# A change to a kernel

A Trainium2 kernel in raw Bass. Each change is traced through the code before it is run; then its result is given, and at the end why.

## The inputs

From the reference program:

~~~python
D_MODEL = 1024
BATCH = 1
SEQ = 512
DEPTH = 1
MEM_LEN = 256
EPS = 1e-6
S5_WIDTH = 512
S5_GROUP = 16
S5_GROUPS = S5_WIDTH // S5_GROUP
S5_STATE = 64
SGU_WIDTH = 1024
SGU_HEADS = 8
SGU_HEAD_DIM = SGU_WIDTH // SGU_HEADS
CHUNK = 128
XATTN_HEADS = 4
XATTN_HEAD_DIM = D_MODEL // XATTN_HEADS
D_FF = ((8 * D_MODEL // 3 + 255) // 256) * 256
OFF_U = S5_WIDTH
OFF_V = OFF_U + SGU_WIDTH
OFF_GA = OFF_V + SGU_WIDTH
OFF_GB = OFF_GA + D_MODEL
IN_COLS = OFF_GB + D_MODEL
DEPTH_2 = 2
HEAD_DIM = 64
BLOCK = 128
ROPE_THETA = 10000.0
FOX_HEADS = 8
DSA_HEADS = 8
IDX_HEADS = 4
IDX_DIM = 64
DSA_TOPK_MAX = 256
RET_HEADS = 8
SWA_Q_HEADS = 8
SWA_KV_HEADS = 2
SWA_WINDOW = 128
N_BRANCH = 4
BRANCH_WIDTH = 8 * HEAD_DIM
D_FF_2 = 2816
CONV_WIDTH = 3
N_IN = sum(COL_SIZES)
_drawn_inputs = setup_inputs
def setup_inputs(seed=0):
    out = dict(first_inputs(seed))
    for name, value in second_inputs(seed + 1).items():
        if name != "x":
            out[name + "_2"] = value
    return out
def setup_inputs(seed=0):
    import zlib
    import numpy as np
    out = dict(_drawn_inputs(seed))
    spreads = {}
    factors = {'s5_lam_re': 64.0,
     'sgu_ln_g': 6.073,
     'sgu_ln_b': 6.312,
     'sgu_bias': 3.577,
     'xattn_norm_g': 8.0,
     'mem_norm_g': 6.455,
     'forget_bias_2': 31.544,
     'ret_norm_2': 5.306,
     'attn_sinks_2': 59.47,
     'conv_b_2': 4.88,
     'final_norm_2': 7.737,
     'ffn_norm_g': 6.608,
     'ffn_norm_2': 3.678}
    for name, (base, spread) in spreads.items():
        noise = np.random.default_rng([zlib.crc32(name.encode()), seed]).standard_normal(out[name].shape)
        drawn = base * np.exp(spread * noise) if base else spread * noise
        out[name] = __import__('jax').numpy.asarray(drawn.astype(out[name].dtype))
    for name, factor in factors.items():
        out[name] = (out[name] * factor).astype(out[name].dtype)
    return out
~~~

## The kernel

This version passes the check below. Parts that the changes do not touch are left out, as marked.

~~~python
from contextlib import ExitStack
import numpy as np
import concourse.bass as bass
from concourse import mybir
ALU = mybir.AluOpType
ACT = mybir.ActivationFunctionType
F32 = mybir.dt.float32
F32R = mybir.dt.float32r
AXX = mybir.AxisListType.X
P = 128
T = 512
NB = T // P
D = 1024
KD = D // P
# ... lines 15 to 19 left out
H = 8
HD = 64
# ... lines 22 to 37 left out
MF, MW, MVB, MVD, MIX2 = 0, 8, 12, 76, 204
SLOTS = 8
ARENA = 27776
SPLITS = 4
# ... lines 42 to 55 left out
PRIMED = 1
class Ring:
    def __init__(self):
        self.slot, self.split, self.before, self.landed, self.units = {}, {}, {}, {}, {}
        self.room, self.split_room = {}, {}
        at = before = 0
        pieces, owner, split_owner = [0] * SLOTS, [0] * SLOTS, [0] * SPLITS
        stages = [("a", 0, pad_units(FIRST))] + [("b", l, pad_units(LAYER)) for l in range(LAYERS)]
        for stage, l, parts in stages:
            for part in parts:
                reps, body = (part[1], part[2]) if part[0] == "loop" else (1, part)
# ... lines 67 to 94 left out
              "xo0", "xo1", "ss_ff", (5, ["upa", "upb"]), "upc", "dn0", "dn1", "ss_fin"]
JOBS_LAYER = ["vecs", "ss_at", "mix1", "mix2", "ix1", "ix2", "ix3", "qB", "qA", "kA", "lf", "vA",
              "ft", "fb0", "fb1", "tA", "tB", "qC", "kC", "vC", "qD", "gC", "tC", "tD",
# ... lines 98 to 103 stand in the diff
        seq, count = 0, [0, 0]
        for stage, l, jobs in [("a", 0, JOBS_FIRST)] + [("b", l, JOBS_LAYER) for l in range(LAYERS)] + [
                ("c", 0, JOBS_LAST)]:
            for job in jobs:
                reps, body = job if isinstance(job, tuple) else (1, [job])
                for i in range(reps):
# ... lines 110 to 115 left out
    def nth(self, name, l=0, i=0):
        v = self.before[(name, 0, 0)]
        for reg, other in ((l, (1, 0)), (i, (0, 1))):
            if (name,) + other in self.before:
                v = v + reg * (self.before[(name,) + other] - self.before[(name, 0, 0)])
        return v
# ... lines 122 to 160 left out
W_AT, W_FF, W_RET, W_CB, W_C2, W_C0, W_C1 = 0, 8, 16, 20, 64, 108, 152
W_ROWS1, W_ROWS2 = 108, 88
def two_blocks(nc, I, out):
    ring, jobs = Ring(), Jobs()
    ds = bass.ds
    with ExitStack() as ctx:
        def sb(name, *shape):
            return ctx.enter_context(nc.sbuf_tensor(name, [P, *shape], F32))
# ... lines 169 to 172 left out
        S = Signals()
# ... lines 174 to 176 left out
        drained = [S["half0_drained"], S["half1_drained"]]
        ps = [ctx.enter_context(nc.psum_tensor(f"half{h}", [P, 4 * T], F32)) for h in range(2)]
# ... lines 179 to 185 left out
        C, at = {}, 0
# ... lines 187 to 191 left out
        vec = sb("vec", W_ROWS1 + W_ROWS2)
        vec0 = sb("vec0", V_ROWS)
        rms = sb("rms", T)
        qz = sb("qz", 2, T)
# ... lines 196 to 198 left out
        with nc.sbuf_tensor("arena", [P, ARENA], F32) as arena:
# ... lines 200 to 209 left out
        def banks(h, n=4, w=T):
            return ps[h][:, 0:n * T].rearrange("p (a b) -> p a b", b=T)[:, :, 0:w]
# ... lines 212 to 243 left out
        Q, K, V = A(0, NB, T), A(2048, NB, T), A(4096, NB, T)
        qB, gC, qD = A(6144, NB, T), K, Q
        mix1, mix2 = A(8192, NB, T), A(10240, NB, MIX2)
        kBB, kII, kDD = A(11056, T), A(11568, T), A(4096, 2, T)
        selb = A(12080, 1280)
        logit = A(13360, 2, 1280)
        probT = A(15920, 1280)
        fb, part = A(17200, H, T), A(17200, NB, T)
        otm = A(21296, NB, T)
        yAH, yAL, yBH, yBL = R(23344, NB, T), R(25392, NB, T), R(6144, NB, T), R(11056, NB, T)
        yCH, yCL, yDH, yDL = R(19248, NB, T), R(2048, NB, T), R(0, NB, T), R(4096, NB, T)
# ... lines 255 to 265 left out
        causal = [(0, 0, 128, 896, 0), (1, 0, 256, 1024, 128), (2, 0, 384, 512, 384), (3, 0, 512, 0, 768)]
        window = [(0, 0, 128, 896, 0), (1, 0, 256, 1024, 128), (2, 128, 256, 512, 384), (3, 256, 256, 0, 640)]
        forward = [(0, 512, 0, 0), (1, 384, 512, 512), (2, 256, 1024, 896), (3, 128, 896, 1152)]
        def turned_blocks(blocks):
            return [(j, b, k0, at) for j in range(NB) for b, k0, n, _, at in blocks if k0 <= j * P < k0 + n]
        def nth_head(br, l):
            return l * (4 * H) + ("fox", "dsa", "ret", "swa").index(br) * H
        def nth_soft(br, l):
            return l * (3 * H) + ("fox", "dsa", "swa").index(br) * H
        def done(eng, name, l=0, i=0):
            eng.wait_ge(weights_used, ring.at(ring.before, name, ring.units[name] - 1, l, i) + 1)
        def plain(eng):
# ... lines 278 to 284 stand in the diff
                    assert ring.at(table, name, u, 0, reps) == ring.at(table, after, u, 0, 0)
        def lin(w, r0, c0):
            return lambda u: [(slice(0, 512), w[ds(r0 + u * P, P), ds(c0, 512)])]
        block = ctx.enter_context(nc.Block())
        @block.sync
        def _(sp):
            sp.dma_start(x_in, I["x"].rearrange("(b p) d -> p b d", p=P)).then_inc(S["x_loaded"], 16)
            def load(name, pieces, l=0, i=0):
                for u in range(ring.units[name]):
# ... lines 294 to 298 left out
                    for cols, src in pieces(u):
                        sp.dma_start(slot[:, s, cols], src).then_inc(landed[s], 16)
# ... lines 301 to 327 left out
            with sp.Fori(0, LAYERS) as l:
                r = l * D
                sp.wait_ge(S["vecs_turned"], 1)
                sp.wait_ge(S["merged_b"], PRIMED + l * 6)
                seen = S["layer_vecs_loaded"]
                for at, n, key in ((W_AT, 8, "attn_norm_2"), (W_FF, 8, "ffn_norm_2"), (W_RET, 4, "ret_norm_2"), (W_CB, 44, "conv_b_2")):
                    sp.dma_start(vrow[at:at + n, 0, :], I[key][ds(l, 1), :].rearrange("o (r p) -> (o r) p", p=P)).then_inc(seen, 16)
                taps = I["conv_w_2"]
                sp.dma_start(vrow[W_C2:W_C2 + 44, 0, :], taps[ds(l * 3 + 2, 1), :].rearrange("o (r p) -> (o r) p", p=P)).then_inc(seen, 16)
                sp.dma_start(vrow[0:88, 1, :], taps[ds(l * 3, 2), :].rearrange("o (r p) -> (o r) p", p=P)).then_inc(seen, 16)
                sp.dma_start(sink[:, :], I["attn_sinks_2"][ds(l, 1), :].to_broadcast([P, H])).then_inc(seen, 16)
                sp.dma_start(fbias[0:H, :], I["forget_bias_2"][ds(l, 1), :].rearrange("o h -> h o")).then_inc(seen, 16)
                def cols(*pieces):
# ... lines 341 to 374 left out
        def _(pe):
            def fill(name, l=0, i=0):
                h, n = jobs.half[name], jobs.nth(name, l, i)
                if not isinstance(n, int) or n > 0:
                    pe.wait_ge(drained[h], n)
                return ps[h]
            def linear(name, act, l=0, i=0, n=T, tokens=None, cols=512, ready=None):
                o = fill(name, l, i)
                last = ring.units[name] - 1
                for k in range(last + 1):
# ... lines 385 to 388 left out
                    high, rest = act(k)
# ... lines 390 to 422 left out
            pe.sem_inc(S["s5_out"], PRIMED)
# ... lines 424 to 463 left out
            with pe.Fori(0, 2) as c:
# ... lines 465 to 475 left out
                def out_of_states(t):
                    e, d, j = t // 8, t % 8 // 4, t % 4
                    pe.wait_ge(S["s5_back_dve"], c * 16 + t + 1)
                    pe.wait_ge(S["s5_back_pool"], PRIMED + c * 16 + t + 1)
                    if t % 8 == 0:
                        pe.wait_ge(S["s5_y_read"], PRIMED + c * 2)
# ... lines 482 to 494 left out
            pe.wait_ge(S["s5_y_read"], PRIMED + 4)
# ... lines 496 to 578 left out
            with pe.Fori(0, LAYERS) as l:
# ... lines 580 to 587 left out
                pe.wait_ge(S["roped"], PRIMED + l * 5 + 1)
# ... lines 589 to 607 left out
                for b in range(NB):
                    if b == 0:
                        plain(pe)
# ... lines 611 to 613 left out
                for g in range(2):
                    o = fill(f"bfb{g}", l)
                    for h in range(4):
                        for n, part_of_sum in enumerate((fFH, fFL)):
# ... lines 618 to 632 stand in the diff
                    def head(i, p, last):
# ... lines 634 to 640 stand in the diff
                            scores(i + 1, p)
                        pe.wait_ge(S["heads_turned_read"], nth_soft(br, l) + h + 1)
                        pe.wait_ge(S["heads_out_read"], PRIMED + nth_head(br, l) + h)
# ... lines 644 to 654 stand in the diff
                    head(3, 0, True)
                    head(3, 1, True)
                    pe.wait_ge(S["heads_out_read"], PRIMED + nth_head(br, l) + H)
                def turn_out(name):
                    o = fill(name, l)
                    for c in range(NB):
                        for b in range(NB):
# ... lines 662 to 671 stand in the diff
                linear("bvC", stream, l, tokens=NB)
                for name in ("bqD", "bgC"):
                    pe.wait_ge(drained[jobs.half[name]], jobs.nth(name, l))
                pe.wait_ge(S["roped"], PRIMED + l * 5 + 4)
                read_out(pe, "bvC", l)
                def ret_scores(i, p):
                    h = i * 2 + p
                    pe.wait_ge(S["heads_staged"], nth_head("ret", l) + h + 1)
                    pe.wait_ge(S["heads_scores_read"], PRIMED + nth_head("ret", l) + h)
                    for j, n, at, _ in forward:
                        mm = pe.matmul(ps[0][:, at:at + n], qz[:, p, j * P:j * P + P],
                                       Q[:, ds(i, 1), j * P:T].rearrange("p a b -> p (a b)"), start=True, stop=True)
                    mm.then_inc(S["heads_scores"], 1)
                def ret_out(i, p):
                    h = i * 2 + p
                    pe.wait_ge(S["heads_scores_read"], PRIMED + nth_head("ret", l) + h + 1)
                    pe.wait_ge(S["heads_out_read"], PRIMED + nth_head("ret", l) + h)
                    for b in range(NB):
                        for j in range(b + 1):
                            at = forward[j][3] + (b - j) * P
                            mm = pe.matmul(ps[1][:, 3 * T + b * HD:3 * T + b * HD + HD], logit[:, p, at:at + P],
                                           V[:, j, ds(i * P + p * HD, HD)], start=(j == 0), stop=(j == b))
# ... lines 694 to 700 left out
                ret_scores(3, 1)
                ret_out(3, 0)
                ret_out(3, 1)
# ... lines 704 to 714 stand in the diff
                        linear(f"bgt{n}", stream, l, c)
                        if n == 2:
                            pe.wait_ge(S["yc_split"], l + 1)
                        linear(f"bbr{n}", split(high, rest), l, c)
                linear("bwo0", halves(merged_bH, merged_bL), l, ready=lambda k: (S[f"merged_b_split{k // 4}"], l + 1))
                linear("bwo1", halves(merged_bH, merged_bL), l)
                square_sum("bss_ff", l)
                with pe.Fori(0, 5) as i:
                    linear("bupa", stream, l, i, ready=normed("bss_ff", l))
# ... lines 724 to 736 left out
        def _(act):
# ... lines 738 to 748 left out
            def evac(dst, src, h, func=ACT.Copy, **kw):
                act.activation(dst, src, func, **kw).then_inc(drained[h], 1)
            def round_units(name, l, i, units, cols):
                for u in units:
                    s, p = ring.slot[(name, u)], ring.split[(name, u)]
                    act.wait_ge(landed[s], ring.at(ring.landed, name, u, l, i))
                    free = ring.at(ring.before, name, u, l, i) + ring.split_room[(name, u)]
                    if not isinstance(free, int) or free > 0:
                        act.wait_ge(weights_used, free)
                    act.activation(wH[:, p, 0:cols], slot[:, s, 0:cols], ACT.Copy).then_inc(weights_high, 1)
            def ahead(name, l=0, i=0, cols=512):
                round_units(name, l, i, range(SPLITS), cols)
            def others(name, l=0, i=0, cols=512):
                round_units(name, l, i, range(SPLITS, ring.units[name]), cols)
            def square_first(name, src):
                act.activation(squares(name), src, ACT.Square).then_inc(S["squared_first"], 1)
# ... lines 765 to 774 left out
            def round_norm(name, l=0):
                for k in range(KD):
                    act.wait_ge(S["normed_chunk"], split_chunks(name, l) + k + 1)
                    act.activation(nH[:, k, :], squares(name)[:, k, :], ACT.Copy).then_inc(S["normed_high"], 1)
# ... lines 779 to 798 left out
            R = [row[0:32, n, :] for n in range(24)]
# ... lines 800 to 806 left out
            act.activation(R[13], R[11], ACT.Sin, bias=half_pi[0:32, :], scale=-TWO_PI).then_inc(S["s5_circle"], 1)
# ... lines 808 to 829 left out
            with act.Fori(0, 2) as c:
                act.wait_ge(S["s5_out"], PRIMED + c * 16)
# ... lines 832 to 837 left out
                def turns(t):
# ... lines 839 to 841 left out
                    act.activation(whole[:, t % 2, :], rms[:, :], ACT.Identity, scale=rate, bias=rounder).then_inc(S["s5_turns"], 1)
                turns(0)
                turns(1)
                for t in range(16):
# ... lines 846 to 848 left out
                    if t >= 3:
                        act.wait_ge(S["s5_back_dve"], c * 16 + t - 2)
                        act.wait_ge(S["s5_back_pool"], PRIMED + c * 16 + t - 2)
# ... lines 852 to 858 left out
            act.wait_ge(S["s5_y_read"], PRIMED + 4)
            act.activation(uT, uT, ACT.Gelu_apprx_tanh).then_inc(S["s5_gelu"], 1)
            act.wait_ge(S["s5_gelu"], 1)
            act.activation(yH, uT, ACT.Copy).then_inc(S["ya_high"], 1)
# ... lines 863 to 867 left out
            act.activation(yH, uT, ACT.Copy).then_inc(S["ya_high"], 1)
# ... lines 869 to 884 left out
            act.activation(mH, mT, ACT.Copy).then_inc(S["mem_high"], 1)
# ... lines 886 to 890 left out
            with act.Fori(0, 2) as c:
# ... lines 892 to 894 left out
                for n, (key, then) in enumerate((("ga", "gb"), ("gb", None))):
                    done(act, "a" + key, 0, c)
                    act.wait_ge(drained[jobs.half["apa"]], jobs.nth("apa", 0, c) + (n - 1))
# ... lines 898 to 904 left out
            def round_merged(c, ready, merged, high, signal):
                act.wait_ge(*ready)
                act.activation(high[c], merged[:, 4 * c:4 * c + 4, :], ACT.Copy).then_inc(signal, 1)
# ... lines 908 to 942 left out
            def x_exp(h):
                act.wait_ge(S["x_max"], h + 1)
                p, half = h % 2, jobs.half[f"axs{h}"]
                for b in range(NB):
                    ins = act.activation(xp[:, p, b, :], ps[half][:, b * M:b * M + M], ACT.Exp, scale=float((D // 4) ** -0.5),
                                         bias=stat[:, 64 + 4 * p + b:65 + 4 * p + b], accum_out=stat[:, 72 + 4 * p + b:73 + 4 * p + b])
                ins.then_inc(drained[half], 1)
# ... lines 950 to 952 left out
            def x_outs(h):
                act.wait_ge(S["x_out"], h + 1)
                act.activation(xoH[:, 2 * h:2 * h + 2, :], banks(jobs.half[f"axv{h}"], n=2), ACT.Copy).then_inc(S["xo_high"], 1)
# ... lines 956 to 974 left out
            def round_ff(raw, g):
                act.activation(ffH[:, ds(g * 2, 2), :], raw, ACT.Copy).then_inc(S["ff_high"], 1)
# ... lines 977 to 979 left out
            def silu_a(name, p, i=0):
                done(act, name, 0, i)
                act.activation(sg_a[:, p, :, :], banks(jobs.half[name], n=2), ACT.Silu).then_inc(S["silu_a"], 1)
# ... lines 983 to 1004 left out
            with act.Fori(0, LAYERS) as l:
# ... lines 1006 to 1009 left out
                ahead("bmix1", l)
                root("bss_at", l)
                round_norm("bss_at", l)
                def rope_read(name, dst, turn_no):
                    done(act, name, l)
                    act.wait_ge(S["roped"], PRIMED + l * 5 + turn_no)
                    h = jobs.half[name]
                    act.activation(dst, banks(h), ACT.Copy)
                    for r in range(0, P, 32):
                        ins = act.activation(part[r:r + 32, :, :], banks(h)[r ^ 32:(r ^ 32) + 32, :, :], ACT.Copy)
# ... lines 1020 to 1027 stand in the diff
                evac(mix2, banks(h, w=MIX2), h)
                act.wait_ge(S["roped"], PRIMED + l * 5 + 1)
                for r in (0, HD):
                    act.activation(kBB[r:r + HD, :], mix1[0:HD, 2, :], ACT.Copy)
                    ins = act.activation(kII[r:r + HD, :], mix1[HD:P, 2, :], ACT.Copy)
                ins.then_inc(S["kk_copied"], 1)
                for b in range(1, NB):
                    act.wait_ge(S["index_dots"], l * 3 + b)
                    act.wait_ge(S["index_scored"], PRIMED + l * 3 + b - 1)
# ... lines 1037 to 1051 left out
                evac(fx[0:H, :], ps[h][0:H, 0:T], h, ACT.Identity, bias=fbias[0:H, :])
# ... lines 1053 to 1056 left out
                act.activation(fe[0:H, :], fe[0:H, :], ACT.Ln, bias=ones[0:H, 0:1]).then_inc(S["forget_log"], 1)
                others("bvA", l)
                ahead("bqC", l)
                done(act, "bvA", l)
                evac(V, banks(jobs.half["bvA"]), jobs.half["bvA"])
# ... lines 1062 to 1067 stand in the diff
                    evac(fb[:, 4 * g:4 * g + 4, :], banks(h), h)
# ... lines 1069 to 1075 stand in the diff
                            act.wait_ge(S["heads_inverse"], PRIMED + nth_soft(br, l) + h - 1)
                        act.wait_ge(S["heads_scores_read"], PRIMED + nth_head(br, l) + h + 1)
                        if sinks:
                            act.activation(stat[:, 88 + 4 * p:92 + 4 * p], stat[:, 64 + 4 * p:68 + 4 * p], ACT.Exp,
                                           bias=sink[:, ds(h, 1)])
                        for b, _, n, _, at in blocks:
                            ins = act.activation(logit[:, p, at:at + n], logit[:, p, at:at + n], ACT.Exp,
                                                 bias=stat[:, 64 + 4 * p + b:65 + 4 * p + b],
                                                 accum_out=stat[:, 72 + 4 * p + b:73 + 4 * p + b])
                        ins.then_inc(S["heads_probs"], 1)
                    n = len(turned_blocks(blocks)) * P
                    def head(i, p, last):
                        h = i * 2 + p
                        if not last:
# ... lines 1090 to 1096 stand in the diff
                            exps(i + 1, 0)
# ... lines 1098 to 1103 stand in the diff
                    head(3, 0, True)
                    head(3, 1, True)
                def turn_out(name, k, high):
                    act.wait_ge(S["y_turned"], l * 4 + k)
# ... lines 1108 to 1116 stand in the diff
                rope_read("bqC", Q, 2)
                others("bkC", l)
                ahead("bvC", l)
                rope_read("bkC", K, 3)
                others("bvC", l)
                ahead("bqD", l)
                done(act, "bvC", l)
                evac(V, banks(jobs.half["bvC"]), jobs.half["bvC"])
# ... lines 1125 to 1129 left out
                def ret_head(i, p, last):
                    h = i * 2 + p
                    if not last:
                        act.wait_ge(S["heads_scores"], nth_head("ret", l) + h + 1)
                        act.wait_ge(S["heads_scores_read"], PRIMED + nth_head("ret", l) + h + 1)
                        ret_stage(i + 1, p)
                    act.wait_ge(S["heads_out"], nth_head("ret", l) + h + 1)
                    act.activation(otm[:, :, ds(i * P + p * HD, HD)], ps[1][:, 3 * T:3 * T + NB * HD]
                                   .rearrange("p (b d) -> p b d", d=HD), ACT.Copy).then_inc(S["heads_out_read"], 1)
                act.wait_ge(S["roped"], PRIMED + l * 5 + 4)
# ... lines 1140 to 1149 left out
                act.activation(stat[:, 0:32], stat[:, 32:64], ACT.Sqrt, bias=eps, scale=1.0 / HD).then_inc(S["group_std"], 1)
                others("bqD", l)
                ahead("bgC", l)
                rope_read("bqD", qD, 4)
                for g in range(2):
                    for r in (0, HD):
                        ins = act.activation(kDD[r:r + HD, g, :], mix1[HD * g:HD * g + HD, 3, :], ACT.Copy)
                ins.then_inc(S["kk_copied"], 1)
# ... lines 1158 to 1172 stand in the diff
                        act.wait_ge(drained[jobs.half["bbr0"]], jobs.nth("bbr0", l, c) + (n - 1))
                        h = jobs.half[f"bgt{n}"]
# ... lines 1175 to 1182 stand in the diff
                square_half("bss_ff", l)
                others("bwo1", l)
                ahead("bupa", l)
# ... lines 1186 to 1188 left out
                def conv_last(name, g, p, i=0):
                    done(act, name, l, i)
# ... lines 1191 to 1231 left out
        def _(dve):
            link = Chain(dve, S["dve_step"])
            for name in ("heads_scores_read", "heads_out_read", "heads_inverse", "s5_y_read", "roped", "index_scored", "merged_b"):
                dve.sem_inc(S[name], PRIMED)
# ... lines 1236 to 1264 left out
            def rest(part, whole_value, high):
                return dve.tensor_tensor(part, whole_value, plainly(high), ALU.subtract)
# ... lines 1267 to 1272 left out
            def add_back(jobs_of, name, l=0, next_l=0):
# ... lines 1274 to 1276 left out
                dve.tensor_tensor(hT[:, 0:4, :], hT[:, 0:4, :], banks(h), ALU.add).then_inc(S["residual"], 1)
                dve.wait_ge(S["residual"], parts + 1)
                dve.sem_inc(drained[h], 1)
# ... lines 1280 to 1282 left out
                for k in range(4):
                    dve.tensor_tensor(hT[:, 4 + k, :], hT[:, 4 + k, :], banks(h)[:, k, :], ALU.add).then_inc(S["residual"], 1)
                dve.wait_ge(S["residual"], parts + 5)
                dve.sem_inc(drained[h], 1)
# ... lines 1287 to 1291 left out
            R = [row[0:32, n, :] for n in range(24)]
# ... lines 1293 to 1335 left out
            with dve.Fori(0, 2) as c:
# ... lines 1337 to 1341 left out
                def rotate(t):
                    dve.wait_ge(S["s5_driven"], c * 16 + t + 1)
                    dve.wait_ge(S["s5_trig"], c * 16 + t + 1)
                    dve.wait_ge(S["s5_out"], PRIMED + c * 16 + (t - 2 if t >= 3 else 0))
# ... lines 1346 to 1349 left out
                def scan(t):
                    p, d = t % 2, t % 8 // 4
                    dve.wait_ge(S["s5_z"], c * 16 + t + 1)
                    dve.wait_ge(S["s5_back_pool"], PRIMED + c * 16 + (t - 1 if t >= 2 else 0))
# ... lines 1354 to 1364 left out
                def output(e):
                    dve.wait_ge(S["s5_out"], PRIMED + c * 16 + 8 * e + 8)
# ... lines 1367 to 1382 left out
            rest(yL, uT, yH).then_inc(S["ya_split"], 1)
# ... lines 1384 to 1387 left out
            rest(yL, uT, yH).then_inc(S["ya_split"], 1)
# ... lines 1389 to 1405 left out
            rest(mL, mT, mH).then_inc(S["mem_split"], 1)
            read_out(dve, "azu0")
            read_out(dve, "azu1")
            for g in range(2):
# ... lines 1410 to 1415 left out
                ins.then_inc(drained[half], 1)
# ... lines 1417 to 1419 left out
            for g in range(2):
# ... lines 1421 to 1423 left out
                rest(zuL[:, half, :], zu[:, half, :], zuH[:, half, :]).then_inc(S["yb_split"], 1)
            dve.wait_ge(S["yb_split"], 2)
            with dve.Fori(0, 2) as c:
# ... lines 1427 to 1429 left out
                dve.tensor_tensor(merged_a[:, ds(c * 4, 4), :], banks(h), gate_a[0], ALU.mult).then_inc(drained[h], 1)
# ... lines 1431 to 1433 left out
                dve.tensor_tensor(gate_a[1], banks(h), gate_a[1], ALU.mult).then_inc(S["gated_a"], 1)
# ... lines 1435 to 1438 left out
                dve.sem_inc(drained[h], 1)
            dve.wait_ge(S["merged_a_high"], 2)
            rest(merged_aL[:, 4:8, :], merged_a[:, 4:8, :], merged_aH[1]).then_inc(S["merged_a_split1"], 1)
# ... lines 1442 to 1457 left out
            def x_rest(h):
                dve.wait_ge(S["xo_high"], h + 1)
                half, two = jobs.half[f"axv{h}"], slice(2 * h, 2 * h + 2)
                rest(xoL[:, two, :], banks(half, n=2), xoH[:, two, :]).then_inc(drained[half], 1)
# ... lines 1462 to 1473 left out
            def ff_rest(raw, g, n):
                dve.wait_ge(S["ff_high"], n + 1)
                rest(ffL[:, ds(g * 2, 2), :], raw, ffH[:, ds(g * 2, 2), :]).then_inc(S["ff_split"], 1)
            def gate_up(name, g, p, i=0):
                dve.wait_ge(S["silu_a"], g + 1)
                h = jobs.half[name]
                dve.tensor_tensor(ff_raw[:, p, :, :], sg_a[:, p, :, :], banks(h)[:, 2:4, :], ALU.mult).then_inc(drained[h], 1)
# ... lines 1481 to 1490 left out
            with dve.Fori(0, LAYERS) as l:
                read_out(dve, "bvecs", l)
                split_norm("bss_at", vec[:, W_AT:W_AT + KD], l)
                def rope(name, buf, n):
                    read_out(dve, name, l)
                    turned = Chain(dve, S["rope_step"], l * 10 + n * 2)
                    cos, sin = (C[x].unsqueeze(1).to_broadcast([P, NB, T]) for x in ("cos", "sin"))
                    turned(dve.tensor_tensor(buf, buf, cos, ALU.mult))
# ... lines 1499 to 1504 stand in the diff
                dve.tensor_scalar(wi, mix2[:, :, MW:MW + 4], float(4 ** -0.5 * 64 ** -0.5), None, ALU.mult)\
                   .then_inc(S["index_weights"], 1)
                dve.wait_ge(S["index_weights"], l + 1)
                steps = Chain(dve, S["index_step"], l * 12)
                for b in range(1, NB):
# ... lines 1510 to 1515 left out
                    dve.tensor_tensor(score[b], score[b], C["cmask"][:, T - n:T], ALU.add).then_inc(S["index_scored"], 1)
                assert steps.n == 12
                dve.wait_ge(S["index_scored"], PRIMED + l * 3 + 3)
                plain(dve)
                with dve.Fori(0, TOPK // 8) as r:
                    taken = Chain(dve, S["topk_step"], l * (6 * TOPK // 8) + r * 6)
                    best = [None] + [stat[:, 112 + 8 * (b - 1):120 + 8 * (b - 1)] for b in range(1, NB)]
                    for b in range(1, NB):
                        plain(dve)
                        taken(dve.max(best[b], score[b]))
                    for b in range(1, NB):
                        plain(dve)
                        taken(dve.match_replace(score[b], best[b], score[b], GONE))
                dve.tensor_copy(selb[:, 0:P], C["cmask"][:, T - P:T])
                for b in range(1, NB):
                    at = causal[b][4]
# ... lines 1532 to 1538 stand in the diff
                steps(dve.tensor_scalar(fx[0:H, :], fx[0:H, :], 0.0, None, ALU.min))
                steps(dve.tensor_tensor(fx[0:H, :], fx[0:H, :], fe[0:H, :], ALU.subtract))
                dve.tensor_tensor_scan(fF[0:H, :], ones[0:H, 0:1].to_broadcast([H, T]), fx[0:H, :], 0.0, ALU.mult, ALU.add)\
                   .then_inc(S["forget_sum"], 1)
                dve.wait_ge(S["forget_sum"], l + 1)
# ... lines 1544 to 1550 stand in the diff
                        biases = {b: bias(b, k0, n, to, h) for b, k0, n, _, to in blocks}
                        if br == "fox":
                            if not first:
                                dve.wait_ge(S["heads_turned"], nth_soft(br, l) + h - 1)
                            for b, k0, n, at, to in blocks:
                                ins = dve.scalar_tensor_tensor(out=logit[:, p, to:to + n], in0=biases[b], scalar=ftm[:, b, ds(h, 1)],
                                                               in1=fb[:, ds(h, 1), k0:k0 + n].rearrange("p a b -> p (a b)"),
                                                               op0=ALU.add, op1=ALU.subtract)
                                biases[b] = logit[:, p, to:to + n]
                            ins.then_inc(S["fox_biased"], 1)
                            dve.wait_ge(S["fox_biased"], l * H + h + 1)
# ... lines 1562 to 1568 stand in the diff
                        if sinks:
                            dve.tensor_scalar(mx, mx, sink[:, ds(h, 1)], None, ALU.max).then_inc(S["sink_max"], 1)
                            dve.wait_ge(S["sink_max"], l * H + h + 1)
                        dve.tensor_scalar(mx, mx, -1.0, None, ALU.mult).then_inc(S["heads_scores_read"], 1)
                    def head(i, p, last):
# ... lines 1574 to 1576 left out
                        dve.wait_ge(S["heads_out"], nth_head(br, l) + h + 1)
                        total = stat[:, 72 + 4 * p:76 + 4 * p]
                        if sinks:
                            dve.tensor_tensor(total, total, stat[:, 88 + 4 * p:92 + 4 * p], ALU.add).then_inc(S["sink_sum"], 1)
                            dve.wait_ge(S["sink_sum"], l * H + h + 1)
# ... lines 1582 to 1591 stand in the diff
                    head(3, 0, True)
                    head(3, 1, True)
                def y_rest(name, k, part, high):
                    dve.wait_ge(S["y_high"], l * 4 + k)
                    h = jobs.half[name]
                    rest(part, banks(h), high).then_inc(drained[h], 1)
                read_out(dve, "bft", l)
# ... lines 1599 to 1606 stand in the diff
                def ret_decayed(i, p):
                    h = i * 2 + p
                    dve.wait_ge(S["ret_decay"], l * H + h + 1)
                    dve.wait_ge(S["heads_scores"], nth_head("ret", l) + h + 1)
                    for j, n, at, to in forward:
                        ins = dve.tensor_tensor(logit[:, p, to:to + n], ps[0][:, at:at + n], decay[:, p, 0:n], ALU.mult)
                    ins.then_inc(S["heads_scores_read"], 1)
                plain(dve)
# ... lines 1615 to 1617 left out
                dve.wait_ge(S["heads_out_read"], PRIMED + nth_head("ret", l) + H)
                grouped = otm.rearrange("p b (h d) -> p (b h) d", d=HD)
# ... lines 1620 to 1622 left out
                steps(dve.tensor_scalar(mean, mean, 1.0 / HD, None, ALU.mult))
                dve.tensor_tensor(grouped, grouped, wide(mean, HD), ALU.subtract).then_inc(S["group_centred"], 1)
                dve.wait_ge(S["group_squared"], l + 1)
                dve.tensor_reduce(var, gsq.rearrange("p b (h d) -> p (b h) d", d=HD), AXX, ALU.add).then_inc(S["group_var"], 1)
                dve.wait_ge(S["group_std"], l + 1)
                steps(dve.reciprocal(mean, mean))
# ... lines 1629 to 1643 stand in the diff
                        read_out(dve, f"bgt{n}", l, c)
                        done(dve, f"bbr{n}", l, c)
                        h = jobs.half[f"bbr{n}"]
                        sums = merged_b[:, ds(c * 4, 4), :]
                        gate = gate_b[n % 2]
                        dve.tensor_tensor(gate if n else sums, banks(h), gate, ALU.mult).then_inc(S["gated_b"], 1)
                        dve.wait_ge(S["gated_b"], l * 8 + c * 4 + n + 1)
                        if n:
                            dve.tensor_tensor(sums, sums, gate, ALU.add).then_inc(S["merged_b"], 1)
                            dve.wait_ge(S["merged_b"], PRIMED + l * 6 + c * 3 + n)
                        dve.sem_inc(drained[h], 1)
                dve.wait_ge(S["merged_b_high"], l * 2 + 2)
                rest(merged_bL[:, 4:8, :], merged_b[:, 4:8, :], merged_bH[1]).then_inc(S["merged_b_split1"], 1)
                add_back("bwo", "bss_ff", l, l)
                split_norm("bss_ff", vec[:, W_FF:W_FF + KD], l)
                def conv_group(name, g, p, i=0):
# ... lines 1660 to 1670 left out
                    ins.then_inc(drained[h], 1)
# ... lines 1672 to 1681 left out
        def _(pool):
# ... lines 1683 to 1688 left out
            pool.sem_inc(S["s5_back_pool"], PRIMED)
# ... lines 1690 to 1703 left out
            pool.wait_ge(S["normed_split"], KD)
# ... lines 1705 to 1723 left out
            pool.wait_ge(S["s5_y_read"], PRIMED + 4)
            pool.memset(qz[:, :, :], 0.0).then_inc(S["zeros_set"], 1)
# ... lines 1726 to 1791 left out
~~~

## The check

Each version is built for the chip and then run in the instruction-level simulator with its race detector on. The run must end, and the outputs must be finite and agree with the reference within bounds. A version can fail by a data race, a semaphore race, a deadlock, NaN or inf, wrong values, a read of memory that it has not written, or a refusal by the build. The simulator fills memory that was never written with NaN and refuses most reads of bytes that still belong to an earlier tile.

## Change 1, to the kernel above

~~~diff
--- before.py
+++ after.py
@@ -98,6 +98,7 @@
               (2, [f"{s}{n}" for n in range(4) for s in ("gt", "br")]), "wo0", "wo1", "ss_ff",
               (5, ["upa", "upb"]), "upc", "dn0", "dn1"]
 JOBS_LAST = ["ss_fin", "out0", "out1"]
+AFTER = {"fox": ("btA", "btB"), "dsa": ("btB", "bqC"), "swa": ("btD", "bgt0")}
 class Jobs:
     def __init__(self):
         self.half, self.before = {}, {}
@@ -278,7 +279,7 @@
             eng.nop(nofuse=True)
         def read_out(eng, name, l=0, i=0):
             eng.wait_ge(drained[jobs.half[name]], jobs.nth(name, l, i) + 1)
-        for name, reps, after in (("aupa", 5, "aupc"), ("bupa", 5, "bupc")):
+        for name, reps, after in (("aupa", 5, "aupc"), ("bupa", 5, "bupc"), ("bgt0", 2, "bwo0")):
             for u in range(ring.units[name]):
                 assert ring.slot[(name, u)] == ring.slot[(after, u)] and ring.split_room[(name, u)] == ring.split_room[(after, u)]
                 for table in (ring.before, ring.landed):
@@ -618,15 +619,16 @@
                             mm = pe.matmul(o[:, h * T:h * T + T], onehot[0:H, 4 * g + h, :], part_of_sum[0:H, :],
                                            start=(n == 0), stop=(n == 1))
                     mm.then_inc(S["forget_spread"], 1)
-                def attend(br, blocks, keys, values, after):
-                    for name in after:
-                        pe.wait_ge(drained[jobs.half[name[0]]], jobs.nth(name[0], l, name[1]))
+                def attend(br, blocks, keys, values, after, meanwhile=None):
+                    scored, turned_half = (ps[jobs.half[name]] for name in after)
+                    def half_free(name):
+                        pe.wait_ge(drained[jobs.half[name]], jobs.nth(name, l))
                     def scores(i, p):
                         h = i * 2 + p
                         pe.wait_ge(S["heads_staged"], nth_head(br, l) + h + 1)
                         pe.wait_ge(S["heads_scores_read"], PRIMED + nth_head(br, l) + h)
                         for b, k0, n, at, _ in blocks:
-                            mm = pe.matmul(ps[0][:, at:at + n], qz[:, p, b * P:b * P + P], keys(i, k0, n),
+                            mm = pe.matmul(scored[:, at:at + n], qz[:, p, b * P:b * P + P], keys(i, k0, n),
                                            start=True, stop=True)
                         mm.then_inc(S["heads_scores"], 1)
                     turned = turned_blocks(blocks)
@@ -634,7 +636,7 @@
                         h = i * 2 + p
                         pe.wait_ge(S["heads_probs"], nth_soft(br, l) + h + 1)
                         for n, (j, b, k0, at) in enumerate(turned):
-                            mm = pe.transpose(ps[1][:, n * P:n * P + P],
+                            mm = pe.transpose(turned_half[:, n * P:n * P + P],
                                               logit[:, p, at + j * P - k0:at + j * P - k0 + P], ident)
                         mm.then_inc(S["heads_turned"], 1)
                         if not last:
@@ -644,11 +646,16 @@
                         for b in range(NB):
                             mine = [(n, j) for n, (j, bb, _, _) in enumerate(turned) if bb == b]
                             for n, j in mine:
-                                mm = pe.matmul(ps[1][:, 3 * T + b * HD:3 * T + b * HD + HD], probT[:, n * P:n * P + P],
+                                mm = pe.matmul(turned_half[:, 3 * T + b * HD:3 * T + b * HD + HD], probT[:, n * P:n * P + P],
                                                values(j, i, p), start=(n == mine[0][0]), stop=(n == mine[-1][0]))
                         mm.then_inc(S["heads_out"], 1)
+                    half_free(after[0])
                     scores(0, 0)
                     scores(0, 1)
+                    if meanwhile:
+                        meanwhile()
+                    half_free(after[1])
+                    plain(pe)
                     with pe.Fori(0, 3) as i:
                         head(i, 0, False)
                         head(i, 1, False)
@@ -662,10 +669,10 @@
                             mm = pe.transpose(o[:, c * T + b * P:c * T + b * P + P], otm[:, b, c * P:c * P + P], ident)
                     mm.then_inc(S["y_turned"], 1)
                 attend("fox", causal, lambda i, k0, n: K[:, ds(i, 1), k0:k0 + n].rearrange("p a b -> p (a b)"),
-                       lambda j, i, p: V[:, j, ds(i * P + p * HD, HD)], (("btA", 0), ("btB", 0)))
-                turn_out("btA")
+                       lambda j, i, p: V[:, j, ds(i * P + p * HD, HD)], AFTER["fox"])
                 attend("dsa", causal, lambda i, k0, n: kBB[:, k0:k0 + n],
-                       lambda j, i, p: mix2[:, j, MVB:MVB + HD], (("btB", 0), ("bqC", 0)))
+                       lambda j, i, p: mix2[:, j, MVB:MVB + HD], AFTER["dsa"],
+                       lambda: turn_out("btA"))
                 turn_out("btB")
                 for name in ("bqC", "bkC"):
                     linear(name, stream, l)
@@ -704,11 +711,12 @@
                 pe.wait_ge(S["heads_out_read"], PRIMED + nth_head("ret", l) + H)
                 linear("bqD", stream, l)
                 linear("bgC", stream, l)
-                pe.wait_ge(S["group_normed"], l + 1)
-                turn_out("btC")
+                def turn_normed():
+                    pe.wait_ge(S["group_normed"], l + 1)
+                    turn_out("btC")
                 pe.wait_ge(S["kk_copied"], l * 2 + 2)
                 attend("swa", window, lambda i, k0, n: kDD[:, ds(i // 2, 1), k0:k0 + n].rearrange("p a b -> p (a b)"),
-                       lambda j, i, p: mix2[:, j, ds(i // 2 * HD + MVD, HD)], (("btD", 0), ("bgt0", 0)))
+                       lambda j, i, p: mix2[:, j, ds(i // 2 * HD + MVD, HD)], AFTER["swa"], turn_normed)
                 turn_out("btD")
                 with pe.Fori(0, 2) as c:
                     for n, (high, rest) in enumerate(((yAH, yAL), (yBH, yBL), (yCH, yCL), (yDH, yDL))):
@@ -1020,8 +1028,16 @@
                     ins.then_inc(drained[h], 1)
                 others("bmix1", l)
                 ahead("bmix2", l, cols=MIX2)
-                rope_read("bmix1", mix1, 0)
-                others("bmix2", l, cols=MIX2)
+                done(act, "bmix1", l)
+                act.wait_ge(S["roped"], PRIMED + l * 5)
+                h = jobs.half["bmix1"]
+                act.activation(mix1[:, 0:2, :], banks(h, n=2), ACT.Copy)
+                for r in range(0, P, 32):
+                    if r == HD:
+                        round_units("bmix2", l, 0, range(SPLITS, SPLITS + 2), MIX2)
+                    ins = act.activation(part[r:r + 32, 0:2, :], banks(h, n=2)[r ^ 32:(r ^ 32) + 32, :, :], ACT.Copy)
+                ins.then_inc(S["mix1_copied"], 1)
+                round_units("bmix2", l, 0, range(SPLITS + 2, KD), MIX2)
                 ahead("bqB", l)
                 done(act, "bmix2", l)
                 h = jobs.half["bmix2"]
@@ -1062,6 +1078,8 @@
                 act.wait_ge(S["forget_turned"], l * 2 + 2)
                 h = jobs.half["bft"]
                 evac(ftm[:, :, :], ps[h][:, 0:NB * H].rearrange("p (b h) -> p b h", h=H), h)
+                act.wait_ge(S["roped"], PRIMED + l * 5 + 2)
+                plain(act)
                 for g in range(2):
                     act.wait_ge(S["forget_spread"], l * 2 + g + 1)
                     h = jobs.half[f"bfb{g}"]
@@ -1069,7 +1087,8 @@
                 def stage(br, src, i, p, scale=HD ** -0.5):
                     act.activation(qz[HD * p:HD * p + HD, p, :], src[HD * p:HD * p + HD, ds(i, 1), :]
                                    .rearrange("p a b -> p (a b)"), ACT.Copy, scale=scale).then_inc(S["heads_staged"], 1)
-                def attend(br, blocks, src, sinks=False):
+                def attend(br, blocks, src, sinks=False, meanwhile=None):
+                    turned_half = ps[jobs.half[AFTER[br][1]]]
                     def exps(i, p, first=False):
                         h = i * 2 + p
                         if not first:
@@ -1090,7 +1109,7 @@
                             act.wait_ge(S["heads_scores"], nth_head(br, l) + h + 1)
                             stage(br, src, i + 1, p)
                         act.wait_ge(S["heads_turned"], nth_soft(br, l) + h + 1)
-                        act.activation(probT[:, 0:n], ps[1][:, 0:n], ACT.Copy).then_inc(S["heads_turned_read"], 1)
+                        act.activation(probT[:, 0:n], turned_half[:, 0:n], ACT.Copy).then_inc(S["heads_turned_read"], 1)
                         if p == 0:
                             exps(i, 1)
                         elif not last:
@@ -1098,6 +1117,8 @@
                     stage(br, src, 0, 0)
                     stage(br, src, 0, 1)
                     exps(0, 0, True)
+                    if meanwhile:
+                        meanwhile()
                     with act.Fori(0, 3) as i:
                         head(i, 0, False)
                         head(i, 1, False)
@@ -1108,9 +1129,7 @@
                     act.activation(high, banks(jobs.half[name]), ACT.Copy).then_inc(S["y_high"], 1)
                 read_out(act, "bqA", l)
                 attend("fox", causal, Q)
-                turn_out("btA", 1, yAH)
-                act.wait_ge(S["roped"], PRIMED + l * 5 + 2)
-                attend("dsa", causal, qB)
+                attend("dsa", causal, qB, meanwhile=lambda: turn_out("btA", 1, yAH))
                 turn_out("btB", 2, yBH)
                 others("bqC", l)
                 ahead("bkC", l)
@@ -1158,15 +1177,15 @@
                 others("bgC", l)
                 done(act, "bgC", l)
                 evac(gC, banks(jobs.half["bgC"]), jobs.half["bgC"], ACT.Silu)
-                read_out(act, "btC", l)
-                act.activation(yCH, gC, ACT.Copy).then_inc(S["y_high"], 1)
+                def gated_high():
+                    read_out(act, "btC", l)
+                    act.activation(yCH, gC, ACT.Copy).then_inc(S["y_high"], 1)
                 act.wait_ge(S["roped"], PRIMED + l * 5 + 5)
-                attend("swa", window, qD, sinks=True)
+                attend("swa", window, qD, sinks=True, meanwhile=gated_high)
+                ahead("bgt0", l)
                 turn_out("btD", 4, yDH)
                 with act.Fori(0, 2) as c:
                     for n in range(4):
-                        if n == 0:
-                            ahead("bgt0", l, c)
                         others(f"bgt{n}", l, c)
                         ahead(f"bbr{n}", l, c)
                         done(act, f"bgt{n}", l, c)
@@ -1175,8 +1194,9 @@
                         evac(gate_b[n % 2], banks(h), h, ACT.Sigmoid)
                         if n < 3:
                             ahead(f"bgt{n + 1}", l, c)
+                        else:
+                            ahead("bgt0", l, c + 1)
                 round_merged(0, (S["merged_b"], PRIMED + l * 6 + 3), merged_b, merged_bH, S["merged_b_high"])
-                ahead("bwo0", l)
                 round_merged(1, (S["merged_b"], PRIMED + l * 6 + 6), merged_b, merged_bH, S["merged_b_high"])
                 others("bwo0", l)
                 ahead("bwo1", l)
@@ -1499,6 +1519,16 @@
                     turned(dve.tensor_tensor(part, part, sin, ALU.mult))
                     dve.tensor_tensor(buf, buf, part, ALU.add).then_inc(S["roped"], 1)
                     dve.wait_ge(S["roped"], PRIMED + l * 5 + n + 1)
+                done(dve, "bmix1", l)
+                dve.wait_ge(S["roped"], PRIMED + l * 5)
+                h = jobs.half["bmix1"]
+                dve.tensor_copy(mix1[:, 2:4, :], banks(h)[:, 2:4, :])
+                for r in range(0, P, 32):
+                    ins = dve.tensor_copy(part[r:r + 32, 2:4, :], banks(h)[r ^ 32:(r ^ 32) + 32, 2:4, :])
+                ins.then_inc(S["mix1_swapped"], 1)
+                dve.wait_ge(S["mix1_swapped"], l + 1)
+                dve.wait_ge(S["mix1_copied"], l + 1)
+                dve.sem_inc(drained[h], 1)
                 rope("bmix1", mix1, 0)
                 read_out(dve, "bmix2", l)
                 wi = stat[:, 96:112].rearrange("p (b h) -> p b h", h=4)
@@ -1532,7 +1562,6 @@
                     ins = dve.tensor_scalar(selb[:, at:at + (b + 1) * P], score[b], GONE, NEG, ALU.not_equal, ALU.mult)
                 ins.then_inc(S["selected"], 1)
                 dve.wait_ge(S["selected"], l + 1)
-                rope("bqB", qB, 1)
                 dve.wait_ge(S["forget_log"], l + 1)
                 dve.tensor_copy(onehot[0:H, :, :], ident[0:H, 0:H].unsqueeze(2).to_broadcast([H, H, P]))
                 steps = Chain(dve, S["forget_sum_step"], l * 2)
@@ -1544,7 +1573,9 @@
                 dve.tensor_copy(fFH[0:H, :], fF[0:H, :]).then_inc(S["forget_high"], 1)
                 dve.wait_ge(S["forget_high"], l + 1)
                 rest(fFL[0:H, :], fF[0:H, :], fFH[0:H, :]).then_inc(S["forget_split"], 1)
-                def attend(br, blocks, bias, sinks=False):
+                rope("bqB", qB, 1)
+                def attend(br, blocks, bias, sinks=False, meanwhile=None):
+                    scored, turned_half = (ps[jobs.half[name]] for name in AFTER[br])
                     def scores(i, p, first=False):
                         h = i * 2 + p
                         mx = stat[:, 64 + 4 * p:68 + 4 * p]
@@ -1562,7 +1593,7 @@
                         dve.wait_ge(S["heads_scores"], nth_head(br, l) + h + 1)
                         plain(dve)
                         for b, k0, n, at, to in blocks:
-                            ins = dve.tensor_tensor_reduce(logit[:, p, to:to + n], ps[0][:, at:at + n], biases[b], 1.0, -3e38,
+                            ins = dve.tensor_tensor_reduce(logit[:, p, to:to + n], scored[:, at:at + n], biases[b], 1.0, -3e38,
                                                            ALU.add, ALU.max, mx[:, b:b + 1])
                         ins.then_inc(S["heads_max"], 1)
                         dve.wait_ge(S["heads_max"], nth_soft(br, l) + h + 1)
@@ -1582,10 +1613,12 @@
                         dve.reciprocal(stat[:, 80 + 4 * p:84 + 4 * p], total).then_inc(S["heads_inverse"], 1)
                         dve.wait_ge(S["heads_inverse"], PRIMED + nth_soft(br, l) + h + 1)
                         dve.tensor_tensor(otm[:, :, ds(i * P + p * HD, HD)],
-                                          ps[1][:, 3 * T:3 * T + NB * HD].rearrange("p (b d) -> p b d", d=HD),
+                                          turned_half[:, 3 * T:3 * T + NB * HD].rearrange("p (b d) -> p b d", d=HD),
                                           wide(stat[:, 80 + 4 * p:84 + 4 * p], HD), ALU.mult).then_inc(S["heads_out_read"], 1)
                     scores(0, 0, True)
                     scores(0, 1, True)
+                    if meanwhile:
+                        meanwhile()
                     with dve.Fori(0, 3) as i:
                         head(i, 0, False)
                         head(i, 1, False)
@@ -1599,8 +1632,8 @@
                 read_out(dve, "bfb0", l)
                 read_out(dve, "bfb1", l)
                 attend("fox", causal, lambda b, k0, n, to, h: C["cmask"][:, T - n:T])
-                y_rest("btA", 1, yAL, yAH)
-                attend("dsa", causal, lambda b, k0, n, to, h: selb[:, to:to + n])
+                attend("dsa", causal, lambda b, k0, n, to, h: selb[:, to:to + n],
+                       meanwhile=lambda: y_rest("btA", 1, yAL, yAH))
                 y_rest("btB", 2, yBL, yBH)
                 rope("bqC", Q, 2)
                 rope("bkC", K, 3)
@@ -1629,15 +1662,16 @@
                 dve.tensor_tensor(grouped, grouped, wide(mean, HD), ALU.mult).then_inc(S["group_normed"], 1)
                 rope("bqD", qD, 4)
                 read_out(dve, "bgC", l)
-                dve.wait_ge(S["y_turned"], l * 4 + 3)
-                h = jobs.half["btC"]
-                for c in range(NB):
-                    ins = dve.scalar_tensor_tensor(out=gC[:, c, :], in0=ps[h][:, c * T:c * T + T], scalar=vec[:, W_RET + c:W_RET + c + 1],
-                                                   in1=gC[:, c, :], op0=ALU.mult, op1=ALU.mult)
-                ins.then_inc(drained[h], 1)
-                dve.wait_ge(S["y_high"], l * 4 + 3)
-                rest(yCL, gC, yCH).then_inc(S["yc_split"], 1)
-                attend("swa", window, lambda b, k0, n, to, h: C["band"][:, 2 * P - n:2 * P], sinks=True)
+                def gated():
+                    dve.wait_ge(S["y_turned"], l * 4 + 3)
+                    h = jobs.half["btC"]
+                    for c in range(NB):
+                        ins = dve.scalar_tensor_tensor(out=gC[:, c, :], in0=ps[h][:, c * T:c * T + T], scalar=vec[:, W_RET + c:W_RET + c + 1],
+                                                       in1=gC[:, c, :], op0=ALU.mult, op1=ALU.mult)
+                    ins.then_inc(drained[h], 1)
+                    dve.wait_ge(S["y_high"], l * 4 + 3)
+                    rest(yCL, gC, yCH).then_inc(S["yc_split"], 1)
+                attend("swa", window, lambda b, k0, n, to, h: C["band"][:, 2 * P - n:2 * P], sinks=True, meanwhile=gated)
                 y_rest("btD", 4, yDL, yDH)
                 with dve.Fori(0, 2) as c:
                     for n in range(4):
~~~

### Trace

1. The hunks in order.
- `AFTER` names the PSUM half pairs for fox, dsa and swa.
- A build assertion is added for `bgt0` with 2 trips against `bwo0`.
- PE `attend` uses `scored` and `turned_half` instead of `ps[0]` and `ps[1]`, splits the drained waits, and gains `meanwhile`.
- `btA` turns inside dsa, `btC` inside swa.
- ACT `bmix1`: banks 0-1 only, with rounding of `bmix2` units 4,5 then 6,7; new signal `mix1_copied`.
- ACT waits `roped` +2 before `fb`. ACT `attend` reads `turned_half`, with `meanwhile` for `yAH` and `yCH`.
- `ahead("bgt0")` moves before the loop and to the end of each trip; `ahead("bwo0")` is removed.
- DVE copies banks 2-3 of `bmix1` (`mix1_swapped`) and increments `drained`. `rope("bqB")` moves after `forget_split`. `attend` and its `meanwhile` match the others.

2. Do the halves alternate? The lines that fill `jobs.half` are left out. The old waits used `btA` and `btB` to free both halves, then `btB` and `bqC`, then `btD` and `bgt0`, so each pair covers both. Write half(btA)=x and half(btB)=y; then half(bqC)=x. In the job list tC, tD, gt0 are adjacent, so half(btC)=half(bgt0) under the alternation that the pairs show.

3. `bmix1` split. PE finishes all its matmuls, and both engines wait `done(...,"bmix1",l)`. ACT reads banks 0-1 and DVE banks 2-3, which the Trainium skill's PSUM page allows at one time. The destinations are `mix1[:,0:2]` against `[:,2:4]`, and the same in `part`: disjoint. Source rows r^32 for r=0,32,64,96 are 32,0,96,64, each block 32 partitions long. `tensor_copy` has one PSUM input and SBUF fp32 output: legal. DVE waits `mix1_swapped` at l+1 and `mix1_copied` at l+1, then increments `drained` once, the count the old `ins.then_inc` gave. `rope("bmix1")` follows both waits, so its reads of both engines' bytes are ordered.

4. Could DVE's new writes meet earlier users of the arena in layer 1? `done` rests on PE's last `bmix1` matmul. That matmul follows ACT's rounding of the last unit, and ACT's queue is strict FIFO, so earlier ACT accesses are before it. PE completes matmuls in order. `roped` at PRIMED+5 covers the earlier ropes. Nothing open remains in the printed lines.

5. Does rounding `bmix2` units 4,5 between the copies block? Unit 4 needs a split buffer freed by PE using an earlier unit of `bmix2`. PE's fill of `bmix2` waits for the other half (ss_at's, read by `root` already), not for `drained` of `bmix1`. A cycle needs mix1 and mix2 on one half, against step 2. Units 4,5 then 6,7 keep the old order, so `weights_high` values stay aligned.

6. `rope("bqB")` now runs late. Its input `part` is A(17200..19248), and `fb` is A(17200..21296), an overlap. ACT's new `act.wait_ge(S["roped"], PRIMED + l * 5 + 2)` stands before the `fb` evacuations and closes it. Is there a cycle? DVE reaches the rope after `forget_log`, `forget_sum`, `forget_high`; ACT issues `forget_log` before that wait and nothing later is needed. The `rope_step` count stays l*10+2, since ropes keep their order. Where `fF`, `fFH`, `fFL` and `onehot` lie is left out; an overlap with `part` cannot be shown from printed lines. ACT's later `stage` of `qB` is behind the same wait, so the wait removed before dsa is replaced.

7. Fox. `half_free("btA")` then scores in x; `half_free("btB")` before the transposes in y. DVE reads `scored`=x, ACT reads `turned_half[:,0:n]` (at most 1280 columns, banks 0-2), DVE reads bank 3 of y. All three engines index the same `AFTER` entry. The end wait `heads_out_read` at nth+8 makes `otm` full and both halves read.

8. Dsa: scores(0,0) go to y. Is y free of fox readers? Fox's last `heads_out_read` implies the bank 3 read, and its matmul followed `heads_turned_read`. PE scores(0,1) needs `heads_scores_read` +1, given by DVE's scores(0,0). Then `turn_out("btA")` fills x, and ACT, after two stages and `exps(0,0)`, waits `y_turned` l*4+1 and writes `yAH`. DVE, after both scores, waits `y_high` and increments `drained[x]`. PE passes `half_free("bqC")` and transposes into x. No engine waits on something behind its own wait.

9. Can dsa overwrite `otm` before `btA` is turned? DVE's first `otm` write is in head(0,0), after `y_rest`, hence after `y_turned`. `yAH`/`yAL` at 23344..27440 miss `logit` (13360..15920), `probT` (to 17200) and `otm` (to 23344). Middle trip i=1 and the last heads use the old counts. `turn_out("btB")` then writes y after the end wait.

10. Swa: `half_free("btD")` needs `bgC` drained, by ACT's Silu evacuation before its `attend`. Scores go to half(btD) while `btC` is turned into the other half. `turn_normed` waits `group_normed`, which DVE issued before its swa scores. ACT's `gated_high` waits `drained` of `btC`, given by DVE's `gated`, which needs only `y_turned` l*4+3. Then `yCH` gives `y_high`, and DVE writes `yCL`. `gC` is 2048..4096, beside `kDD` 4096..5120 and `qD` 0..2048; `yCH` is 19248..21296. No overlap with swa's operands. `otm` is protected as in step 9. PE's `half_free("bgt0")` sees the `btC` increment.

11. Weight rounding. Old order: bgt0 ahead, others, br0, and so on; new order is identical: before the loop bgt0(0), at c=0,n=3 bgt0(1), at c=1,n=3 bgt0(2), meant as bwo0. `others("bwo0")` follows the merges. The assertion compares slot, split_room, before and landed for trip 2 against `bwo0`. It does not compare `split`. A trip holds 4*(8+4)=48 units, by 1024 and 512 rows, a multiple of both 8 and 4, so slot and split repeat. The layer stride is common. At n=3 the wait is for PE to use `bbr3`'s units, which needs `drained` from DVE's n=2 step and the `yD` data, both earlier. No cycle.

12. New signals come through `S[...]`; the class `Signals` is left out. `c + 1` as an index resembles `stage(br, src, i + 1, p)`.

13. Weighing: no printed line shows a race, cycle or miscount. The riskiest new access is ACT's `fb` write over `part`, closed by the `roped` +2 wait. Next is dsa's transpose into the half holding `btA`, closed by `half_free(after[1])`. Residual doubt is the unseen placement of the forget buffers and the ring tables. The forecast is a pass.

Verdict before the run: it passes the check (chance of passing: 82 in 100).

### Result

The version passed the check.

## Why change 1 passed

A near version failed with a data race:

~~~text
RaceCondition: Single-core race (core 0)
WRITE(arena) without proper synchronization with prior op READ(arena) which is DVE instruction #653, but this WRITE is only synchronized with DVE instructions through #650.
Prior Instruction I-17148 : DVE TensorTensor wait:S[rope_step]>=R[DVE_tmp_17145] out=[dt.float32@arena_set+6144:[[27776, 128], [1, 2048]]] in=[dt.float32@arena_set+6144:[[27776, 128], [1, 2048]], dt.float32@arena_set+17200:[[27776, 128], [1, 2048]]] op=AluOpType.add  update:S[roped]++1
[cut]
~~~

From that version to this one:

~~~diff
--- before.py
+++ after.py
@@ -1079,4 +1079,6 @@
                 h = jobs.half["bft"]
                 evac(ftm[:, :, :], ps[h][:, 0:NB * H].rearrange("p (b h) -> p b h", h=H), h)
+                act.wait_ge(S["roped"], PRIMED + l * 5 + 2)
+                plain(act)
                 for g in range(2):
                     act.wait_ge(S["forget_spread"], l * 2 + g + 1)
@@ -1128,5 +1130,4 @@
                 read_out(act, "bqA", l)
                 attend("fox", causal, Q)
-                act.wait_ge(S["roped"], PRIMED + l * 5 + 2)
                 attend("dsa", causal, qB, meanwhile=lambda: turn_out("btA", 1, yAH))
                 turn_out("btB", 2, yBH)
~~~

It could most easily have broken where `fb` lies over `part`: both start at A(17200), with `part` ending at 19248 and `fb` at 21296. The change moves DVE's `rope("bqB", qB, 1)` behind `forget_split`. In the passing kernel the rope stood before `dve.wait_ge(S["forget_log"], l + 1)`, so PE's `forget_spread`, which depends on the split sums, also put ACT's `fb` evacuations behind the rope. After the move `forget_spread` no longer says anything about the rope.

The new `act.wait_ge(S["roped"], PRIMED + l * 5 + 2)` ahead of the `fb` loop restores the order. It also covers the later `qB` staging, since ACT issues that afterwards.

The near version had this wait only before the dsa `attend`, after `fb` was written. Its message names DVE #653, the add with inputs at 6144 (`qB`) and 17200 (`part`) that updates `roped`. The write was ordered only through #650, likely the `forget_split` subtraction. The writer is cut from the message; by address and by the differing lines it is likely ACT's first `fb` evacuation.

The deciding rule, that a write must be ordered after an earlier engine's read of the same bytes, comes from the message; the skill's overview likewise calls unsynced access a real hazard. On a chip: not run.

The trace in hindsight. The forecast was right. Step 6 decided it: it found `fb` over `part` and closed it with the early `roped` wait, exactly where the near version fails. Recounted: 10 causal blocks give 1280 columns, `bmix2` units 4, 5 then 6, 7, and `drained` incremented once. Steps 2, 5, 7, 8 and 10 rest on left-out half assignments, step 11 on left-out unit counts and ring tables, step 12 on the left-out `Signals`. The pass shows that, in the simulator, the unseen forget buffers and ring tables raised no fault.

To carry over. When a block is moved later on its engine past an increment, check each other engine that relied on that increment to cover the block's reads, above all for buffers that share addresses under two names.
